# A change to a kernel

A Trainium2 kernel in raw Bass. Each change is traced through the code before it is run; then its result is given, and at the end why.

## The inputs

From the reference program:

~~~python
D_MODEL = 1024
BATCH = 1
SEQ = 512
DEPTH = 2
GRID_W = 64
CTX_LEN = 256
HEAD_DIM = 64
GROUP_W = D_MODEL // 4
A_HEADS = GROUP_W // HEAD_DIM
A_KV = A_HEADS // 2
B_HEADS = GROUP_W // HEAD_DIM
B_KV = B_HEADS // 2
F_CH = 64
F_GROUPS = GROUP_W // F_CH
R_HEADS = GROUP_W // HEAD_DIM
MIX_W = 4 * GROUP_W
Q_BLOCK = 128
WINDOW = 128
RET_CHUNK = 128
ROPE_THETA = 10000.0
FF_DIM = -(-8 * D_MODEL // (3 * 256)) * 256
ALPHA = (2.0 * DEPTH) ** 0.25
BETA = (8.0 * DEPTH) ** -0.25
NORM_EPS = 1e-6
NEG_INF = -1e30
F32 = jnp.float32
SPLITS = (A_HEADS * HEAD_DIM, A_KV * HEAD_DIM, A_KV * HEAD_DIM,
          B_HEADS * HEAD_DIM, B_KV * HEAD_DIM, B_KV * HEAD_DIM,
          F_GROUPS * F_CH,
          GROUP_W, GROUP_W, GROUP_W, GROUP_W)
SPLIT_IDX = tuple(int(i) for i in np.cumsum(SPLITS)[:-1])
IN_W = sum(SPLITS)
kernel_name = 'hybrid_parallel_group_dit_block'
_drawn_inputs = setup_inputs
def setup_inputs(seed: int = 0) -> dict:
    key = jax.random.key(seed)
    ks = jax.random.split(key, 20)
    D = D_MODEL
    def nrm(k, shape, s):
        return jax.random.normal(k, shape, F32) * s
    gamma0 = 1.0 - 2.0 ** (-5.0 - jnp.arange(R_HEADS, dtype=F32))
    decay_logit = jnp.log(gamma0 / (1.0 - gamma0))
    return {
        'x': nrm(ks[0], (BATCH, SEQ, D), 1.0),
        'c': nrm(ks[1], (BATCH, D), 1.0),
        'ctx': nrm(ks[2], (BATCH, CTX_LEN, D), 1.0),
        'c_ctx': nrm(ks[3], (D,), 1.0),
        'w_mod': nrm(ks[4], (DEPTH, D, 6 * D), 0.5 * D ** -0.5),
        'b_mod': nrm(ks[5], (DEPTH, 6 * D), 0.02),
        'w_in': nrm(ks[6], (DEPTH, D, IN_W), D ** -0.5),
        'a_q_norm': 1.0 + nrm(ks[7], (DEPTH, HEAD_DIM), 0.02),
        'a_k_norm': 1.0 + nrm(ks[8], (DEPTH, HEAD_DIM), 0.02),
        'b_sink': nrm(ks[9], (DEPTH, B_HEADS), 0.5),
        'f_mix': nrm(ks[10], (DEPTH, F_GROUPS, F_CH, F_CH), F_CH ** -0.5),
        'r_decay': decay_logit[None, None, :] + nrm(ks[11], (DEPTH, 2, R_HEADS), 0.05),
        'r_gn_w': 1.0 + nrm(ks[12], (DEPTH, GROUP_W), 0.02),
        'w_out': nrm(ks[13], (DEPTH, MIX_W, D), BETA * MIX_W ** -0.5),
        'ln1_w': 1.0 + nrm(ks[14], (DEPTH, D), 0.02),
        'ln1_b': nrm(ks[15], (DEPTH, D), 0.02),
        'w_gate_up': nrm(ks[16], (DEPTH, D, 2 * FF_DIM), D ** -0.5),
        'w_down': nrm(ks[17], (DEPTH, FF_DIM, D), BETA * FF_DIM ** -0.5),
        'ln2_w': 1.0 + nrm(ks[18], (DEPTH, D), 0.02),
        'ln2_b': nrm(ks[19], (DEPTH, D), 0.02),
    }
def setup_inputs(seed=0):
    import zlib
    import numpy as np
    out = dict(_drawn_inputs(seed))
    spreads = {}
    factors = {'ctx': 3.921,
     'c_ctx': 2.954,
     'b_mod': 5.306,
     'a_q_norm': 33.922,
     'a_k_norm': 29.09,
     'b_sink': 25.64,
     'r_gn_w': 51.831}
    for name, (base, spread) in spreads.items():
        noise = np.random.default_rng([zlib.crc32(name.encode()), seed]).standard_normal(out[name].shape)
        drawn = base * np.exp(spread * noise) if base else spread * noise
        out[name] = __import__('jax').numpy.asarray(drawn.astype(out[name].dtype))
    for name, factor in factors.items():
        out[name] = (out[name] * factor).astype(out[name].dtype)
    return out
~~~

## The kernel

This version passes the check below. Parts that the changes do not touch are left out, as marked.

~~~python
from contextlib import ExitStack
import numpy as np
import concourse.bass as bass
from concourse import mybir
ALU = mybir.AluOpType
ACT = mybir.ActivationFunctionType
F32 = mybir.dt.float32
R32 = mybir.dt.float32r
AX = mybir.AxisListType.X
P = 128
D = 1024
DEPTH = 2
CTX, SEQ = 256, 512
TOK = CTX + SEQ
NT = TOK // P
CT = CTX // P
HD = 64
# ... lines 18 to 51 left out
def tables():
    f = np.float32
    t = {"ident": np.eye(P, dtype=f)}
# ... lines 55 to 58 left out
    pos = np.arange(SEQ)
# ... lines 60 to 64 left out
    for name, a in (("rope_grid", grid), ("rope_seq", seq)):
        t[name] = a.reshape(SEQ // P, P, 2, HD).transpose(1, 0, 2, 3).astype(f)
    q, j = np.arange(P)[:, None], np.arange(P)[None, :]
    t["mask"] = np.stack([np.where(j >= q, 0, NEG), np.where(j <= q, 0, NEG)], 1).astype(f)
    t["delta"] = (np.arange(-384, 768)[None, :] - q).astype(f)
    a = 2 * np.pi * (np.outer(np.arange(HD), np.arange(HD)) % HD) / HD
    ch = np.zeros((P, 2, P))
    for g in range(2):
        s = slice(g * HD, g * HD + HD)
        ch[s, 0, s] = np.cos(a) / np.sqrt(HD)
        ch[s, 1, s] = -np.sin(a) / np.sqrt(HD)
    t["chan"] = ch.astype(f)
    for name, n in (("dft_lat", SEQ), ("dft_ctx", CTX)):
# ... lines 78 to 82 left out
def build(nc, x, c, ctx_in, c_ctx, w_mod, b_mod, w_in, a_q_norm, a_k_norm, b_sink, f_mix, r_decay,
          r_gn_w, w_out, ln1_w, ln1_b, w_gate_up, w_down, ln2_w, ln2_b, out):
    tab = {k: nc.inline_tensor(v, name="tab_" + k)[tuple(slice(None) for _ in v.shape)] for k, v in tables().items()}
    stack = ExitStack()
    with stack:
        base = (nc.sbuf_base + 63) // 64 * 64
        at = [base]
        def place(name, shape, dt=F32, offset=None):
            size = int(np.prod(shape[1:])) * 4
            if offset is None:
                offset = at[0]
                at[0] += (size + 31) // 32 * 32
            return nc.alloc_sbuf_tensor_at(name, shape, dt, offset=offset)
        X = place("resid", [P, NT, D])
# ... lines 97 to 106 left out
        PR = at[0]
# ... lines 108 to 110 left out
        qk_attn = {"A": place("qk_A", [P, 3, TOK], offset=PR), "B": place("qk_B", [P, 3, TOK], offset=PR + 12288)}
        v_attn = {"A": place("v_A", [P, NT, P], offset=PR + 9216), "B": place("v_B", [P, NT, P], offset=PR + 21504)}
        q_ret = place("q_ret", [P, 2, TOK], offset=PR + 24576)
        k_ret = place("k_ret", [P, 2, TOK], offset=PR + 30720)
        v_ret = place("v_ret", [P, NT, 256], offset=PR + 36864)
        gate_ret = place("gate_ret", [P, NT, 256], offset=PR + 43008)
        u_four = place("u_four", [P, 2, TOK], offset=PR + 49152)
        post = place("post", [P, 2, 512], offset=PR + 55296)
        rope_grid = place("rope_grid", [P, 4, 2, HD], offset=PR + 60160)
        pre = place("pre", [P, NT, 512], offset=BR)
        tmp1 = place("tmp1", [P, 512], offset=BR + 12288)
# ... lines 122 to 128 stand in the diff
        strip_ctx = place("strip_ctx", [P, 2, 640], offset=BR + 7168)
        decayed = place("decayed", [P, 2, 512], offset=BR + 12288)
        dft_lat = place("dft_lat", [P, 4, 2, 512], offset=PR)
        o_ret = place("o_ret", [P, NT, 256], offset=PR + 16384)
        g_mat = place("g_mat", [P, 2, 256], offset=PR + 22528)
# ... lines 134 to 140 stand in the diff
        silu_g = place("silu_g", [P, 2, TOK], offset=PR + 33792)
        hs_hi = place("hs_hi", [P, 3, TOK], R32, offset=PR + 39936)
        hs_lo = place("hs_lo", [P, 3, TOK], R32, offset=PR + 49152)
        xn = place("xn", [P, 2, D], offset=PR + 39936)
        hbuf = place("hbuf", [P, 2, D], offset=PR + 48128)
        bc = place("bc", [P, 4, D], offset=BR)
        mod_acc_ffn = place("mod_acc_ffn", [P, 2, 2, 512], offset=PR + 39936)
        mod_tmp_ffn = place("mod_tmp_ffn", [P, 512], offset=PR + 48128)
        ident = place("ident", [P, P])
        rope_seq = place("rope_seq", [P, 4, 2, HD])
# ... lines 151 to 153 left out
        qk_w = place("qk_w", [P, 2, HD])
        st = place("st", [P, NT, 34])
        c_row = place("c_row", [2 * KC, P], offset=PR)
        c_silu = place("c_silu", [P, 2, KC])
        mod_col = place("mod_col", [P, 4, KC, 2])
        ssq = place("ssq", [P, NT, 6])
        rms = place("rms", [P, NT, 6])
        sink = place("sink", [P, 4])
        nsink = place("nsink", [P, 4])
        lg_raw = place("lg_raw", [P, 8])
        lg = place("lg", [P, 3, 4])
        rowmax = place("rowmax", [P, 4])
        negmax = place("negmax", [P, 4])
        expsum = place("expsum", [P, 4])
# ... lines 168 to 177 stand in the diff
        ps = stack.enter_context(nc.psum_tensor("ps", [P, 8, 512], F32))
        sems = {}
        def sem(*name):
            key = "_".join(str(n) for n in name)
            if key not in sems:
                sems[key] = stack.enter_context(nc.semaphore(key))
            return sems[key]
# ... lines 185 to 195 left out
        def block_tiles(l, b):
            return tiles_of(l) if b in (2, 4) else ALL
        def pre_count(l, b, n):
            return sum(len(block_tiles(l, a)) for a in range(b)) + n + 1
# ... lines 200 to 217 left out
        for key in ORDER:
            for i, _ in enumerate(MOD_BLOCKS.get(key[1], ())):
# ... lines 220 to 225 left out
        def acc_wait(e, l, seg, p, n, nt, last_slot):
            if n == nt - 1:
                e.wait_ge(ring_used, last_slot + 1)
            else:
                need(e, seg + "_acc", l, p * (nt - 1) + n + 1)
# ... lines 231 to 247 left out
        def attn_items(l):
            items = []
            for g in "AB":
                for t in tiles_of(l):
# ... lines 252 to 255 left out
                    else:
                        keys = [0, 1] + [k for k in (t - 1, t, t + 1) if CT <= k < NT]
# ... lines 258 to 272 left out
        FILL_NO = {item: n for n, item in enumerate(i for l in range(DEPTH)
# ... lines 274 to 276 left out
        POOL_NO = {item: n for n, item in enumerate(i for i in FILL_NO if not on_vector(i))}
# ... lines 278 to 283 left out
        def signals(name, l):
            if isinstance(l, tuple):
                if name == "scale_plus_1":
                    return 1
                if name == "h_half":
                    return 0 if l == (DEPTH - 1, 2) else NT if l[0] == "pre" else 2
                if l[0] == "pre":
                    return 0 if name in ("var1", "sd1") else NT
                return len(tiles_of(l[0]))
            nt, blocks = len(tiles_of(l)), [len(block_tiles(l, b)) for b in range(5)]
            n_attn, n_ret, need_ctx = len(attn_items(l)), len(ret_items(l)), l < DEPTH - 1
            return {
                "win_acc": sum(blocks) - 5, "wout_acc": 2 * (nt - 1), "dn_acc": 4 * (nt - 1),
                "pre_ready": sum(blocks), "post_ready": sum(blocks[:4]), "qk_T": sum(blocks[:4]),
                "qk_read": sum(blocks[:4]), "ssq_ready": NT, "rms_sd": NT, "qkw_in": 32 if l == 0 else 64,
# ... lines 299 to 309 stand in the diff
            }[name]
        def need(e, name, l, n):
            before = NORMS[:NORMS.index(l)] if isinstance(l, tuple) else range(l)
            e.wait_ge(sem(name), n + sum(signals(name, k) for k in before))
        block = stack.enter_context(nc.Block())
        @block.sync
        def _(sp):
# ... lines 317 to 325 left out
            for l, seg in ORDER:
                u0 = UNIT0[(l, seg)]
                if seg in MOD_BLOCKS:
                    for i, b in enumerate(MOD_BLOCKS[seg]):
                        m = BLOCK0[(l, seg)] + i
                        if m >= 2:
                            sp.wait_ge(mod_out, sum(MOD_OUT[MOD_KEYS[m - 2]]))
# ... lines 333 to 363 left out
            for n, t in enumerate(LAT):
# ... lines 365 to 368 left out
        def _(pool):
            def split(g, par, j, n_hi):
                nc.gpsimd.tensor_scalar(ring_hi[:, g % RING, :], stage[:, par, j * 512:(j + 1) * 512], 1.0, 0.0,
                                        ALU.mult, ALU.add).then_inc(w_hi, 1)
                pool.wait_ge(w_hi, n_hi)
                nc.gpsimd.tensor_tensor(ring_lo[:, g % RING, :], stage[:, par, j * 512:(j + 1) * 512],
                                        ring_hi[:, g % RING, :].bitcast(F32), ALU.subtract).then_inc(w_ready, 1)
            def mod_terms(item, k):
# ... lines 377 to 384 left out
                nc.gpsimd.tensor_scalar(tmp if k else acc, stage[:, u % 2, (k % 4) * 512:(k % 4 + 1) * 512],
                                        c_silu[:, 1, k:k + 1], 0.0, ALU.mult, ALU.add).then_inc(mod_product, 1)
# ... lines 387 to 390 left out
            def pads(l):
                items, rets = attn_items(l), ret_items(l)
                need(pool, "qk_read", l, sum(len(block_tiles(l, b)) for b in range(4)))
                for a in range(2):
                    other = slice((1 - a) * HD, (1 - a) * HD + HD)
                    z = nc.gpsimd.memset(padded[other, 2 * a:2 * a + 2, :], 0.0)
                need(pool, "pre_ready", l, pre_count(l, 4, len(block_tiles(l, 4)) - 1))
                for a in range(2):
                    z = nc.gpsimd.memset(q_pad_ret[slice((1 - a) * HD, (1 - a) * HD + HD), a, :], 0.0)
                z.then_inc(sem("pad_zero"), 1)
# ... lines 401 to 403 left out
                for i, (g, t, h, _) in enumerate(items):
# ... lines 405 to 407 left out
                    nc.gpsimd.tensor_scalar(padded[rows, h, :], qk_attn[g][rows, h % 2, t * P:(t + 1) * P], 1.0, 0.0,
                                            ALU.mult, ALU.add).then_inc(sem("q_pad"), 1)
# ... lines 410 to 414 left out
                def ret_pad(h):
# ... lines 416 to 419 left out
                    nc.gpsimd.tensor_scalar(q_pad_ret[rows, h % 2, cols], q_ret[rows, h // 2, cols], 1.0, 0.0,
                                            ALU.mult, ALU.add).then_inc(sem("ret_q_pad"), 1)
# ... lines 422 to 430 left out
            def norm_low(key, n, t):
                c = slice(t * P, (t + 1) * P)
                need(pool, "h_hi", key, n + 1)
                nc.gpsimd.tensor_tensor(act_lo[:, :, c], hbuf[:, n % 2, :].rearrange("p (k t) -> p k t", k=KC),
                                        act_hi[:, :, c].bitcast(F32), ALU.subtract).then_inc(sem("act_ready"), 1)
# ... lines 436 to 467 left out
        def _(pe):
# ... lines 469 to 530 left out
            def transposes(key, n):
                need(pe, "xn_ready", key, n + 1)
                if n > 0:
                    need(pe, "h_ready", key, n)
                    if shared_modulation(key, n - 1):
                        nt = NT if key[0] == "pre" else len(tiles_of(key[0]))
# ... lines 537 to 541 left out
            def project(l):
# ... lines 543 to 545 left out
                def tpose(b, n, t):
# ... lines 547 to 553 left out
                    mm.then_inc(sem("qk_T"), 1)
# ... lines 555 to 666 left out
            def retention(l):
# ... lines 668 to 671 left out
                def scores(i):
                    h, s, lat = items[i]
                    cols = slice(CTX, TOK) if lat else slice(0, CTX)
                    need(pe, "ret_q_pad", l, h + 1)
# ... lines 676 to 682 left out
                def values(i):
# ... lines 684 to 689 left out
                    for a in queries:
                        col = (a if lat else 4 + a) * HD
                        mm = nc.tensor.matmul(ps[:, 2 + h % 2, col:col + HD], decayed[:, i % 2, a * P:(a + 1) * P],
                                              v_ret[:, s, h * HD:(h + 1) * HD], start=(first and a == 0),
# ... lines 694 to 706 left out
            def fourier(l):
# ... lines 708 to 719 left out
                for n, t in enumerate(tiles):
                    if n >= 2:
                        need(pe, "ab_ready", l, n - 1)
# ... lines 723 to 725 left out
                    mm.then_inc(sem("ab_done"), 1)
                need(pe, "ab_ready", l, len(tiles))
# ... lines 728 to 744 left out
                                                      start=(n == 0), stop=(n == 3))
                                n += 1
                        mm.then_inc(sem("four_done"), 1)
                for n, t in enumerate(tiles):
                    need(pe, "y_ret_ready", l, n + 1)
# ... lines 750 to 756 stand in the diff
                nt = len(tiles)
                key = (l, 1)
                g = SLOT0[(l, "wout")]
                need(pe, "y_lo", l, nt)
                need(pe, "four_lo", l, 4 if l < DEPTH - 1 else 2)
                pe.wait_ge(mod_out_read, mod_done(l, "modG"))
                for j in range(8):
                    pe.wait_ge(w_ready, g + 1)
                    for n, t in enumerate(tiles):
                        s = slice(t * P, (t + 1) * P)
                        mm = product(ps[:, t, :], act_hi[:, j, s], act_lo[:, j, s], ring_hi[:, g % RING, :],
                                     ring_lo[:, g % RING, :], j == 0, j == 7)
                        if n == nt - 1:
# ... lines 770 to 774 left out
            def last_pass(l, key, tiles, seg, p, g, m, left, ready):
                nt = len(tiles)
                for n, t in enumerate(tiles):
                    s = slice(t * P, (t + 1) * P)
                    if m == 8:
                        need(pe, seg + "_read", l, (p - 1) * nt + n + 1)
                    for j in range(8):
# ... lines 782 to 788 left out
                        if n == nt - 1:
# ... lines 790 to 794 left out
                if key != (DEPTH - 1, 2):
                    for n in range(max(nt - 4, 0), nt):
                        transposes(key, n)
            def gate_up(l, fh):
# ... lines 799 to 802 left out
                def chunk(g, f, i, slot_base, hid_base, first_pair):
# ... lines 804 to 806 left out
                    for j in range(4):
                        pe.wait_ge(w_ready, slot_base + j)
                        for q in range(2):
                            k = 2 * j + q
                            for gu in range(2):
                                w = slice(q * 256 + gu * P, q * 256 + (gu + 1) * P)
                                wh, wl = ring_hi[:, (g + j) % RING, w], ring_lo[:, (g + j) % RING, w]
                                for r in range(parts):
                                    o = ps[:, bank + 2 * gu + r, 0:width]
                                    s = slice(lo_col + r * width, lo_col + (r + 1) * width)
# ... lines 817 to 829 left out
            def down(l, fh):
                tiles = tiles_of(l)
                nt = len(tiles)
                for dh in range(2):
                    p = 2 * fh + dh
                    n_outer = 3 if p == 3 else HALF
                    for j in range(n_outer):
# ... lines 837 to 840 left out
                        for n, t in enumerate(tiles):
# ... lines 842 to 859 left out
            nc.tensor.transpose(ps[:, 0, 0:2 * KC], c_row[:, :], ident[0:2 * KC, 0:2 * KC]).then_inc(sem("c_T"), 1)
# ... lines 861 to 886 left out
        def _(act):
            a = nc.scalar
            def mod_segment(l, seg):
                for i, b in enumerate(MOD_BLOCKS[seg]):
                    m = BLOCK0[(l, seg)] + i
                    n, k = MOD_OUT[(l, seg, i)]
                    if m >= 2:
                        act.wait_ge(mod_out, sum(MOD_OUT[MOD_KEYS[m - 2]]))
# ... lines 895 to 905 left out
            def mod_rows(item, bank):
                l, seg, i = item
                m = BLOCK0[(l, seg)] + i
                act.wait_ge(mod_out, sum(MOD_OUT[MOD_KEYS[m - 2]]))
# ... lines 910 to 925 left out
            def norm_steps(key, tiles):
                last = key == (DEPTH - 1, 2)
                nt = len(tiles)
# ... lines 929 to 931 left out
                for step in range(nt + 5):
                    for s in (5, 4, 3, 2, 1):
# ... lines 934 to 938 left out
                        if s == 1 and key[0] != "pre":
                            need(act, "var1", key, n + 1)
                            a.activation(st[:, t, 14:15], st[:, t, 13:14], ACT.Sqrt, bias=eps[:, :]).then_inc(sem("sd1"), 1)
                        elif s == 2 and not last:
                            need(act, "var2", key, n + 1)
                            a.activation(st[:, t, 31:32], st[:, t, 30:31], ACT.Sqrt, bias=eps[:, :]).then_inc(sem("sd2"), 1)
                        elif s == 3 and not last:
# ... lines 946 to 948 left out
                            a.activation(xn[:, n % 2, :], X[:, t, :], ACT.Identity, bias=st[:, t, 33:34],
                                         scale=st[:, t, 32:33]).then_inc(sem("xn_ready"), 1)
                        elif s == 4 and not last:
# ... lines 952 to 954 left out
                            for k in range(4 if shared_modulation(key, n) else 0, KC):
                                ins = a.activation(hbuf[:, n % 2, k * P:(k + 1) * P], ps[:, 6 + k // 4, (k % 4) * P:(k % 4 + 1) * P],
                                                   ACT.Identity, bias=mod_col[:, 2 * which, k, stream:stream + 1],
                                                   scale=mod_col[:, 2 * which + 1, k, stream:stream + 1])
# ... lines 959 to 965 left out
            def project(l):
                tp = [0]
                def read_T(b, n, t):
                    need(act, "qk_T", l, tp[0] + 1)
                    src = ps[:, 6 + tp[0] % 2, :].rearrange("p (k t) -> p k t", t=P)
                    s = slice(t * P, (t + 1) * P)
# ... lines 972 to 980 left out
                for b in range(5):
                    if 0 < b < 4:
                        if b == 1:
                            for n, t in enumerate(ALL):
                                need(act, "ssq_ready", l, n + 1)
                                a.activation(rms[:, t, :], ssq[:, t, :], ACT.Sqrt, bias=eps[:, :], scale=1.0 / HD).then_inc(sem("rms_sd"), 1)
                        for n, t in enumerate(block_tiles(l, b - 1)):
                            read_T(b - 1, n, t)
                    tiles = block_tiles(l, b)
                    for n, t in enumerate(tiles):
                        if n == len(tiles) - 1:
                            act.wait_ge(ring_used, win_last_slot(l, b) + 1)
                        else:
                            need(act, "win_acc", l, sum(len(block_tiles(l, q)) - 1 for q in range(b)) + n + 1)
                        if 0 < b < 4:
                            need(act, "post_ready", l, pre_count(l, b - 1, len(block_tiles(l, b - 1)) - 1))
# ... lines 997 to 1005 left out
                        else:
                            ins = a.activation(gate_ret[:, t, :], acc[:, 0:256], ACT.Silu)
                        ins.then_inc(sem("pre_ready"), 1)
                for n, t in enumerate(block_tiles(l, 3)):
                    read_T(3, n, t)
            def attention(l):
                items = attn_items(l)
                total = len(items)
                def probabilities(i):
# ... lines 1015 to 1020 left out
                    if g == "B":
                        a.activation(expsink[:, i % 4:i % 4 + 1], negmax[:, i % 4:i % 4 + 1], ACT.Exp, bias=sink[:, h:h + 1])
                    a.activation(probs[:, i % 3, 0:n], flat[:, 0:n], ACT.Exp, bias=negmax[:, i % 4:i % 4 + 1], scale=0.125,
# ... lines 1024 to 1045 left out
                    if s >= 4 and (s - 4) % 4 == 3 and s - 4 < total:
                        out_hi((s - 4) // 4)
                    i, q = divmod(s, 8)
                    if q in (2, 4) and 0 < i <= len(fill):
                        (mod_rows if q == 2 else mod_columns)(fill[i - 1], 7)
            def retention(l):
# ... lines 1052 to 1071 stand in the diff
                    if need_ctx:
                        a.activation(o_ret[:, 0:CT, h * HD:(h + 1) * HD], src[:, 4:6, :], ACT.Copy, scale=0.125)
                    a.activation(o_ret[:, CT:NT, h * HD:(h + 1) * HD], src[:, 0:4, :], ACT.Copy, scale=0.125).then_inc(sem("o_ret_ready"), 1)
                strips(0)
                strips(1)
                fill = ret_fill(l)
# ... lines 1078 to 1084 left out
                            mod_columns(fill[h], 6)
            def fourier(l):
                need_ctx = l < DEPTH - 1
                tiles = tiles_of(l)
                need(act, "ret_scores", l, len(ret_items(l)))
                act.dma_start(gn_w[:, :], r_gn_w[l].partition_broadcast(P)).then_inc(sem("gn_in"), 16)
# ... lines 1091 to 1104 stand in the diff
                if need_ctx:
                    for ch in range(2):
                        need(act, "four_done", l, 2 + ch + 1)
                        a.activation(act_hi[:, 4 + ch, 0:CTX], ps[:, ch, 0:CTX], ACT.Copy).then_inc(sem("four_hi"), 1)
                for n, t in enumerate(tiles):
# ... lines 1110 to 1117 stand in the diff
            def gate_half(l, fh):
                width, parts = (384, 2) if l < DEPTH - 1 else (512, 1)
                lo_col = 0 if l < DEPTH - 1 else CTX
                g0 = SLOT0[(l, f"gu{fh}")]
                def chunk(e, done, free):
                    act.wait_ge(ring_used, done)
# ... lines 1124 to 1134 left out
            def down_hi(l, fh):
                cols = slice(0 if l < DEPTH - 1 else CTX, TOK)
# ... lines 1137 to 1143 left out
            act.dma_start(sel[:, :], tab["sel"]).then_inc(const_in, 16)
            act.dma_start(ident[:, :], tab["ident"]).then_inc(const_in, 16)
            act.dma_start(rope_seq[:, :, :, :], tab["rope_seq"]).then_inc(const_in, 16)
            act.dma_start(mask[:, :, :], tab["mask"]).then_inc(const_in, 16)
            act.dma_start(rope_grid[:, :, :, :], tab["rope_grid"]).then_inc(const_in, 16)
            act.dma_start(X[:, CT:NT, :], x[0].rearrange("(t p) d -> p t d", p=P)).then_inc(x_in, 16)
# ... lines 1150 to 1158 left out
            for l in range(DEPTH):
                tiles = tiles_of(l)
                nt = len(tiles)
                act.dma_start(qk_w[:, 0, :], a_q_norm[l].partition_broadcast(P)).then_inc(sem("qkw_in"), 16)
                act.dma_start(qk_w[:, 1, :], a_k_norm[l].partition_broadcast(P)).then_inc(sem("qkw_in"), 16)
                if l > 0:
                    act.dma_start(rope_grid[:, :, :, :], tab["rope_grid"]).then_inc(sem("qkw_in"), 16)
                    act.dma_start(rope_seq[:, :, :, :], tab["rope_seq"]).then_inc(sem("qkw_in"), 16)
                act.dma_start(sink[:, :], b_sink[l].partition_broadcast(P)).then_inc(sem("sink_in"), 16)
# ... lines 1168 to 1178 stand in the diff
                act.dma_start(chan[:, :, :], tab["chan"]).then_inc(sem("four_in"), 16)
                need(act, "mix_zero", l, 1)
                for g in range(4):
                    r = slice((g % 2) * HD, (g % 2) * HD + HD)
                    act.dma_start(mix_bd[r, g // 2, r], f_mix[l, g]).then_inc(sem("four_in"), 16)
# ... lines 1184 to 1191 left out
                for i, item in enumerate(ffn_fill(l)):
# ... lines 1193 to 1199 left out
        def _(dve):
            v = nc.vector
            step_no = [0]
            def link(ins):
                step_no[0] += 1
                ins.then_inc(sem("dve_step"), 1)
                dve.wait_ge(sem("dve_step"), step_no[0])
            raised = {}
            def done(ins, name):
                raised[name] = raised.get(name, 0) + 1
                ins.then_inc(sem(name), 1)
                dve.wait_ge(sem(name), raised[name])
            def low(dst, src, high):
                return v.tensor_tensor(dst, src, high.bitcast(F32), ALU.subtract)
            def residual(l, seg, p, n, t, nt, last_slot, half, fresh):
                acc_wait(dve, l, seg, p, n, nt, last_slot)
                y = ps[:, t, :]
                cols = slice(half * 512, half * 512 + 512)
                link(v.tensor_tensor(y, y, bc[:, 0 if t >= CT else 1, cols], ALU.mult))
                if fresh:
                    ins = v.scalar_tensor_tensor(X[:, t, cols], X[:, t, cols], ALPHA, y, ALU.mult, ALU.add)
                else:
                    ins = v.tensor_tensor(X[:, t, cols], X[:, t, cols], y, ALU.add)
                done(ins, seg + "_read")
            def half_stats(t, o, h):
                return v.bn_stats(st[:, t, o + 6 * h:o + 6 * h + 6], X[:, t, h * 512:(h + 1) * 512])
            def variance(t, o, signal):
                done(v.bn_aggr(st[:, t, o + 12:o + 14], st[:, t, o:o + 12]), signal)
            def norm_steps(key, tiles, first):
                last = key == (DEPTH - 1, 2)
                which = 0 if key[1] != 1 else 1
                if not last:
# ... lines 1232 to 1234 left out
                    done(v.tensor_scalar_add(mod_col[:, 2 * which + 1, :, :], mod_col[:, 2 * which + 1, :, :], 1.0), "scale_plus_1")
                for step in range(len(tiles) + 3):
                    for s in (3, 2, 1, 0):
# ... lines 1238 to 1241 left out
                        if s == 3 and not last and shared_modulation(key, n):
# ... lines 1243 to 1246 left out
                            for k in range(4):
                                ins = v.tensor_scalar(hbuf[:, n % 2, k * P:(k + 1) * P], ps[:, 6, k * P:(k + 1) * P],
                                                      mod_col[:, 2 * which + 1, k, stream:stream + 1],
                                                      mod_col[:, 2 * which, k, stream:stream + 1], ALU.mult, ALU.add)
                            done(ins, "h_half")
                        if s == 0 and first:
                            first(n, t)
                            link(half_stats(t, 0, 1))
                            variance(t, 0, "var1")
                        elif s == 1:
                            if first:
                                need(dve, "sd1", key, n + 1)
                                link(v.reciprocal(st[:, t, 15:16], st[:, t, 14:15]))
                                if n == 0:
                                    need(dve, "norm_in", key[0], 32 * key[1])
                                link(v.scalar_tensor_tensor(X[:, t, :], X[:, t, :], st[:, t, 12:13], bc[:, 2, :],
                                                            ALU.subtract, ALU.mult))
                                ins = v.scalar_tensor_tensor(X[:, t, :], X[:, t, :], st[:, t, 15:16], bc[:, 3, :],
                                                             ALU.mult, ALU.add)
# ... lines 1266 to 1277 left out
            def project(l):
# ... lines 1279 to 1283 left out
                def rotate(dst, src, heads, grid, t):
# ... lines 1285 to 1293 left out
                    for s in range(2):
                        ins = v.tensor_tensor(t5[:, :, :, s, :], s5[:, :, :, 1 - s, :],
# ... lines 1296 to 1302 left out
                def arrange(b, n, t):
# ... lines 1304 to 1308 left out
                    if b == 0:
# ... lines 1310 to 1317 left out
                        ins = v.tensor_tensor(dst[:, 256:384].rearrange("p (h d) -> p h d", d=HD),
                                              tmp1[:, 256:384].rearrange("p (h d) -> p h d", d=HD),
                                              qk_w[:, 1:2, :].to_broadcast([P, 2, HD]), ALU.mult)
                        if lat:
                            link(ins)
# ... lines 1323 to 1337 left out
                    done(ins, "post_ready")
                    tp[0] += 1
                need(dve, "qkw_in", l, 32 if l == 0 else 64)
                for b in range(4):
                    tiles = block_tiles(l, b)
                    if b == 0:
                        for n, t in enumerate(tiles):
                            need(dve, "pre_ready", l, n + 1)
                            link(v.tensor_tensor(tmp2[:, 0:384], pre[:, t, 0:384], pre[:, t, 0:384], ALU.mult))
                            done(v.reduce_sum(ssq[:, t, :], tmp2[:, 0:384].rearrange("p (h d) -> p h d", d=HD), AX), "ssq_ready")
                    for n, t in enumerate(tiles):
                        need(dve, "pre_ready", l, pre_count(l, b, n))
                        arrange(b, n, t)
            def mod_terms(item, k):
# ... lines 1352 to 1358 left out
                for o in range(2 if on_vector(item) else 1):
# ... lines 1360 to 1362 left out
                    else:
                        ins = v.scalar_tensor_tensor(acc, w, c_k, acc, ALU.mult, ALU.add)
                done(ins, "mod_partial")
            def attention(l):
# ... lines 1367 to 1369 left out
                def maxima(i):
# ... lines 1371 to 1373 left out
                    m = slice(i % 4, i % 4 + 1)
                    link(v.reduce_max(rowmax[:, m], flat[:, 0:len(keys) * P], AX))
                    if g == "A":
                        ins = v.tensor_scalar_mul(negmax[:, m], rowmax[:, m], -0.125)
                    else:
                        ins = v.tensor_scalar(negmax[:, m], rowmax[:, m], -0.125, nsink[:, h:h + 1], ALU.mult, ALU.min)
                    done(ins, "neg_ready")
                def read_T(i):
# ... lines 1382 to 1386 left out
                    done(v.tensor_copy(probs_T[:, i % 2, 0:n], ps[:, 4, 0:n]), "probs_T_ready")
                def output(i):
                    g, t, h, keys = items[i]
                    m = slice(i % 4, i % 4 + 1)
                    q = i // 4
                    if g == "B":
                        link(v.tensor_tensor(expsum[:, m], expsum[:, m], expsink[:, m], ALU.add))
                    link(v.reciprocal(rden[:, m], expsum[:, m]))
# ... lines 1395 to 1397 left out
                    done(v.tensor_scalar_mul(o_attn[:, q % 2, h * HD:(h + 1) * HD], ps[:, 6, 0:HD],
                                        rden[:, m]), "o_read")
                def out_low(q):
                    g, t, _, _ = items[4 * q]
                    need(dve, "o_hi", l, q + 1)
                    ch = 0 if g == "A" else 2
                    c = slice(t * P, (t + 1) * P)
                    done(low(act_lo[:, ch:ch + 2, c], ps[:, 7, 256:512].rearrange("p (k t) -> p k t", t=P),
# ... lines 1406 to 1411 stand in the diff
                    if s < total:
                        maxima(s)
                    if 2 <= s < total + 2:
                        read_T(s - 2)
                    if 3 <= s < total + 3:
# ... lines 1417 to 1422 left out
            def retention(l):
                items = ret_items(l)
                per = len(items) // 4
                def strip_arg(h):
                    link(v.tensor_scalar_mul(strip[:, h % 2, :], delta[:, 0:896], lg[:, 0, h:h + 1]))
                    done(v.scalar_tensor_tensor(strip[:, h % 2, :], delta[:, 0:896], lg[:, 1, h:h + 1], strip[:, h % 2, :],
                                           ALU.mult, ALU.min), "strip_arg")
                def strip_end(h):
                    need(dve, "strip_exp", l, 3 * (h + 1))
                    v.tensor_tensor(strip[:, h % 2, 384:512], strip[:, h % 2, 384:512], ident[:, :], ALU.add)
                    done(v.tensor_tensor(strip_ctx[:, h % 2, :], strip_ctx[:, h % 2, :], ctx_part[:, :], ALU.add), "strip_ready")
                def decays(h):
                    need(dve, "strip_ready", l, h + 1)
                    for i in range(per * h, per * (h + 1)):
                        _, s, lat = items[i]
                        need(dve, "ret_scores", l, i + 1)
                        if i >= 2:
                            need(dve, "ret_values", l, i - 1)
                        n = SEQ if lat else CTX
                        if lat and s < CT:
                            d = strip_ctx[:, h % 2, P - P * s:P - P * s + n]
                        else:
                            k = s - CT if lat else s
                            d = strip[:, h % 2, 384 - P * k:384 - P * k + n]
                        done(v.tensor_tensor(decayed[:, i % 2, 0:n], ps[:, i % 2, 0:n], d, ALU.mult), "decayed_ready")
# ... lines 1448 to 1463 stand in the diff
                strip_arg(3)
                decays(2)
                strip_end(3)
                decays(3)
# ... lines 1468 to 1497 stand in the diff
                    src, c = (ps[:, 6 + ch, :], slice(CTX, TOK)) if n < 2 else (ps[:, ch, 0:CTX], slice(0, CTX))
                    done(low(act_lo[:, 4 + ch, c], src, act_hi[:, 4 + ch, c]), "four_lo")
                for n, t in enumerate(tiles):
                    need(dve, "y_hi", l, n + 1)
# ... lines 1502 to 1509 stand in the diff
                def chunk(e, j, ready):
                    need(dve, "silu_ready", l, ready)
                    pat = dict(r=parts)
                    done(v.tensor_tensor(hid[:, j, lo_col:TOK].rearrange("p (r n) -> p r n", **pat),
                                    silu_g[:, e, lo_col:TOK].rearrange("p (r n) -> p r n", **pat),
                                    ps[:, 4 * e + 2:4 * e + 2 + parts, 0:width], ALU.mult), "hid_ready")
# ... lines 1516 to 1520 left out
            def down_low(l, fh):
                tiles = tiles_of(l)
                nt = len(tiles)
                cols = slice(0 if l < DEPTH - 1 else CTX, TOK)
                def lows(p, js):
                    for j in js:
                        hi_, lo_ = hid_slot(p, j)
                        need(dve, "hid_hi", l, p * HALF + j + 1)
                        done(low(lo_[:, cols], hid[:, j, cols], hi_[:, cols]), "hid_split")
# ... lines 1530 to 1532 left out
                for n, t in enumerate(tiles):
                    residual(l, "dn", p, n, t, nt, dn_slot(l, p, HALF - 1), 0, fh == 0)
                    if fh == 1:
                        link(half_stats(t, 0, 0))
                lows(p + 1, range(2, HALF))
                if fh == 0:
                    for n, t in enumerate(tiles):
                        residual(l, "dn", p + 1, n, t, nt, dn_slot(l, p + 1, HALF - 1), 1, True)
            link(v.memset(pick[:, :, :], 0.0))
            for o in range(2):
                v.memset(pick[:, o, o:o + 1], 1.0)
            done(v.memset(eps[:, :], EPS), "eps_ready")
# ... lines 1545 to 1548 left out
            for l in range(DEPTH):
                tiles = tiles_of(l)
                nt = len(tiles)
# ... lines 1552 to 1557 left out
                for n, t in enumerate(tiles):
                    residual(l, "wout", 0, n, t, nt, last, 0, True)
                    link(half_stats(t, 0, 0))
                def first_1(n, t):
                    residual(l, "wout", 1, n, t, nt, last + 8, 1, True)
                    need(dve, "wout_read", l, nt + n + 1)
                def first_2(n, t):
                    residual(l, "dn", 3, n, t, nt, dn_slot(l, 3, HALF - 1), 1, False)
                    need(dve, "dn_read", l, 3 * nt + n + 1)
# ... lines 1567 to 1575 left out
_OUTS = [((1, SEQ, D), "float32")]
def kernel(**inputs):
# ... lines 1578 to 1587 left out
    for i, (shape, dtype) in enumerate(_OUTS):
# ... lines 1589 to 1594 left out
~~~

## The check

Each version is built for the chip and then run in the instruction-level simulator with its race detector on. The run must end, and the outputs must be finite and agree with the reference within bounds. A version can fail by a data race, a semaphore race, a deadlock, NaN or inf, wrong values, a read of memory that it has not written, or a refusal by the build. The simulator fills memory that was never written with NaN and refuses most reads of bytes that still belong to an earlier tile. The race detector takes semaphore waits and drains, with what follows from them, as order. Queue order serves between TensorE's matmuls and transposes, except in the row-tile case below; on another engine it does not order a compute instruction's write after an earlier compute instruction's read, whatever the distance. It also counts as data races, when nothing orders them, two engines on one PSUM bank and 32-partition quadrant, reads included; two matmuls from different row tiles of one tiling mode into one bank and quadrant; and two Pool instructions in which different Q7 cores both read or both write the same 16 partitions, the cores being counted from each operand's start partition. A wait on an engine's compute instruction covers its earlier compute instructions. Most reads of SBUF or PSUM bytes last written under another tensor's name are refused, padding included.

## Change 1, to the kernel above

~~~diff
--- before.py
+++ after.py
@@ -122,7 +122,7 @@
         tmp2 = place("tmp2", [P, 512], offset=BR + 14336)
         probs = place("probs", [P, 3, TOK], offset=BR)
         probs_T = place("probs_T", [P, 2, TOK], offset=BR + 9216)
-        o_attn = place("o_attn", [P, 2, 256], offset=PR + 55296)
+        o_attn = place("o_attn", [P, 2, 256], offset=PR + 60160)
         delta = place("delta", [P, 1152], offset=PR + 55296)
         ctx_part = place("ctx_part", [P, 640], offset=PR + 60160)
         strip = place("strip", [P, 2, 896], offset=BR)
@@ -134,7 +134,10 @@
         dft_ctx = place("dft_ctx", [P, 2, 2, 256], offset=HI_END - 2 * TOK * 4)
         chan = place("chan", [P, 2, P], offset=LO_END - 2048)
         mix_bd = place("mix_bd", [P, 2, P], offset=LO_END - 1024)
-        y_ret = place("y_ret", [P, 2, 256], offset=PR + 30720)
+        gst = place("gst", [P, NT, 4, 6], offset=PR + 24576)
+        gmv = place("gmv", [P, NT, 4, 2], offset=PR + 25152)
+        gsd = place("gsd", [P, NT, 4], offset=PR + 25344)
+        grs = place("grs", [P, NT, 4], offset=PR + 25440)
         gn_w = place("gn_w", [P, 256], offset=PR + 32768)
         four_ab = place("four_ab", [P, NT, 512], offset=BR)
         hid = place("hid", [P, HALF, TOK], offset=PR)
@@ -168,10 +171,6 @@
         expsink = place("expsink", [P, 4])
         rden = place("rden", [P, 4])
         eps = place("eps", [P, 1])
-        gst = place("gst", [P, 2, 4, 6])
-        gmv = place("gmv", [P, 2, 4, 2])
-        gsd = place("gsd", [P, 2, 4])
-        grs = place("grs", [P, 2, 4])
         sel = place("sel", [3, 2])
         pick = place("pick", [P, 2, 2])
         assert at[0] <= nc.sbuf_usable_end, at[0]
@@ -299,11 +298,11 @@
                 "scores_ready": n_attn, "neg_ready": n_attn, "probs_ready": n_attn, "probs_T_done": n_attn,
                 "probs_T_ready": n_attn, "probs_T2_ready": sum(len(i[3]) > 4 for i in attn_items(l)),
                 "values_done": n_attn, "o_read": n_attn, "o_T": 2 * nt, "o_hi": 2 * nt, "o_T_lo": 2 * nt,
-                "sink_in": 16, "lg_in": 16, "lg_exp": 1, "pad_zero": 1, "q_pad": n_attn, "ret_q_pad": 4, "lg_ln": 1, "delta_in": 16,
+                "sink_in": 16, "lg_in": 16, "lg_exp": 1, "pad_zero": 1, "q_pad": n_attn, "ret_q_pad": 4, "lg_ln": 1, "lg_set": 1, "delta_in": 16,
                 "ret_scores": n_ret, "decayed_ready": n_ret, "ret_values": n_ret, "o_ret_ready": 4,
                 "strip_arg": 4, "strip_exp": 12, "strip_ready": 4,
                 "four_in": 16 * (7 if need_ctx else 6), "gn_in": 16, "mix_zero": 1, "g_done": 1, "g_ready": 1,
-                "ab_done": nt, "ab_ready": nt, "gvar": nt, "gsd": nt, "y_ret_ready": nt, "y_T": nt, "y_hi": nt,
+                "ab_done": nt, "ab_ready": nt, "gvar": 1, "gsd": 1, "y_ret_ready": nt, "y_T": nt, "y_hi": nt,
                 "y_lo": nt, "four_done": 4 if need_ctx else 2, "four_hi": 4 if need_ctx else 2,
                 "four_lo": 4 if need_ctx else 2, "norm_in": 64, "silu_ready": 2 * HALF, "hid_ready": 2 * HALF,
                 "hid_hi": 4 * HALF, "hid_split": 4 * HALF, "wout_read": 2 * nt, "dn_read": 4 * nt,
@@ -750,7 +749,7 @@
                     if n >= 2:
                         need(pe, "y_lo", l, n - 1)
                     for k in range(2):
-                        mm = nc.tensor.transpose(ps[:, 4 + n % 2, k * P:(k + 1) * P], y_ret[:, n % 2, k * P:(k + 1) * P], ident[:, :])
+                        mm = nc.tensor.transpose(ps[:, 4 + n % 2, k * P:(k + 1) * P], o_ret[:, t, k * P:(k + 1) * P], ident[:, :])
                     mm.then_inc(sem("y_T"), 1)
             def mix_out(l):
                 tiles = tiles_of(l)
@@ -1052,20 +1051,17 @@
                 items = ret_items(l)
                 per = len(items) // 4
                 need_ctx = l < DEPTH - 1
-                need(act, "lg_in", l, 16)
-                a.activation(lg_raw[:, :], lg_raw[:, :], ACT.Exp, scale=-1.0).then_inc(sem("lg_exp"), 1)
-                need(act, "lg_exp", l, 1)
-                a.activation(lg_raw[:, :], lg_raw[:, :], ACT.Ln, bias=1.0).then_inc(sem("lg_ln"), 1)
+                need(act, "lg_set", l, 1)
                 def strips(h):
                     if h >= 2:
                         need(act, "decayed_ready", l, per * (h - 1))
-                    need(act, "strip_arg", l, h + 1)
-                    a.activation(strip[:, h % 2, :], strip[:, h % 2, :], ACT.Exp).then_inc(sem("strip_exp"), 1)
                     a.activation(strip_ctx[:, h % 2, :], delta[:, 512:1152], ACT.Exp, scale=lg[:, 0, h:h + 1]).then_inc(sem("strip_exp"), 1)
                     if h >= 1:
                         need(act, "strip_ready", l, h)
                     a.activation(ctx_part[:, :], delta[:, 384:1024], ACT.Exp, scale=lg[:, 1, h:h + 1],
                                  bias=lg[:, 2, h:h + 1]).then_inc(sem("strip_exp"), 1)
+                    need(act, "strip_arg", l, h + 1)
+                    a.activation(strip[:, h % 2, :], strip[:, h % 2, :], ACT.Exp).then_inc(sem("strip_exp"), 1)
                 def head_out(h):
                     need(act, "ret_values", l, per * (h + 1))
                     src = ps[:, 2 + h % 2, :].rearrange("p (t v) -> p t v", v=HD)
@@ -1091,14 +1087,11 @@
                 need(act, "g_done", l, 1)
                 a.activation(g_mat[:, :, :], ps[:, 4, :].rearrange("p (c n) -> p c n", c=2), ACT.Copy).then_inc(sem("g_ready"), 1)
                 need(act, "ret_values", l, len(ret_items(l)))
-                def group_sd(n):
-                    need(act, "gvar", l, n + 1)
-                    a.activation(gsd[:, n % 2, :], gmv[:, n % 2, :, 1], ACT.Sqrt, bias=eps[:, :]).then_inc(sem("gsd"), 1)
-                group_sd(0)
-                group_sd(1)
                 for n, t in enumerate(tiles):
                     need(act, "ab_done", l, n + 1)
                     a.activation(four_ab[:, t, :], ps[:, 4 + (n + 1) % 2, :], ACT.Copy).then_inc(sem("ab_ready"), 1)
+                need(act, "gvar", l, 1)
+                a.activation(gsd[:, 0:len(tiles), :], gmv[:, 0:len(tiles), :, 1], ACT.Sqrt, bias=eps[:, :]).then_inc(sem("gsd"), 1)
                 for ch in range(2):
                     need(act, "four_done", l, ch + 1)
                     a.activation(act_hi[:, 4 + ch, CTX:TOK], ps[:, 6 + ch, :], ACT.Copy).then_inc(sem("four_hi"), 1)
@@ -1110,8 +1103,6 @@
                     need(act, "y_T", l, n + 1)
                     a.activation(act_hi[:, 6:8, t * P:(t + 1) * P], ps[:, 4 + n % 2, 0:256].rearrange("p (k t) -> p k t", t=P),
                                  ACT.Copy).then_inc(sem("y_hi"), 1)
-                    if n + 2 < len(tiles):
-                        group_sd(n + 2)
             def load_norm(l, w, b):
                 act.dma_start(bc[:, 2, :], w[l].partition_broadcast(P)).then_inc(sem("norm_in"), 16)
                 act.dma_start(bc[:, 3, :], b[l].partition_broadcast(P)).then_inc(sem("norm_in"), 16)
@@ -1168,11 +1159,16 @@
                 act.dma_start(lg_raw[:, :], r_decay[l].rearrange("a b -> (a b)").partition_broadcast(P)).then_inc(sem("lg_in"), 16)
                 project(l)
                 need(act, "sink_in", l, 16)
+                need(act, "lg_in", l, 16)
+                a.activation(lg_raw[:, :], lg_raw[:, :], ACT.Exp, scale=-1.0).then_inc(sem("lg_exp"), 1)
+                need(act, "lg_exp", l, 1)
+                a.activation(lg_raw[:, :], lg_raw[:, :], ACT.Ln, bias=1.0).then_inc(sem("lg_ln"), 1)
                 need(act, "post_ready", l, pre_count(l, 3, NT - 1))
+                need(act, "qk_T", l, sum(len(block_tiles(l, b)) for b in range(4)))
+                act.dma_start(delta[:, :], tab["delta"]).then_inc(sem("delta_in"), 16)
                 attention(l)
                 need(act, "values_done", l, len(attn_items(l)))
                 need(act, "o_T", l, 2 * nt)
-                act.dma_start(delta[:, :], tab["delta"]).then_inc(sem("delta_in"), 16)
                 act.dma_start(dft_lat[:, :, :, :], tab["dft_lat"]).then_inc(sem("four_in"), 16)
                 if l < DEPTH - 1:
                     act.dma_start(dft_ctx[:, :, :, :], tab["dft_ctx"]).then_inc(sem("four_in"), 16)
@@ -1406,6 +1402,10 @@
                         act_hi[:, ch:ch + 2, c]), "o_T_lo")
                 need(dve, "pre_ready", l, pre_count(l, 4, len(block_tiles(l, 4)) - 1))
                 done(v.memset(mix_bd[:, :, :], 0.0), "mix_zero")
+                need(dve, "lg_ln", l, 1)
+                v.tensor_scalar_mul(lg[:, 0, :], lg_raw[:, 0:4], -1.0)
+                v.tensor_copy(lg[:, 1, :], lg_raw[:, 4:8])
+                done(v.tensor_scalar_mul(lg[:, 2, :], lg_raw[:, 4:8], -float(SEQ + P)), "lg_set")
                 need(dve, "sink_in", l, 16)
                 link(v.tensor_scalar_mul(nsink[:, :], sink[:, :], -1.0))
                 for s in range(total + 5):
@@ -1448,16 +1448,12 @@
                         if i // 8 < len(fill):
                             mod_terms(fill[i // 8], i % 8)
                 fill = ret_fill(l)
-                need(dve, "lg_ln", l, 1)
-                v.tensor_scalar_mul(lg[:, 0, :], lg_raw[:, 0:4], -1.0)
-                v.tensor_copy(lg[:, 1, :], lg_raw[:, 4:8])
-                link(v.tensor_scalar_mul(lg[:, 2, :], lg_raw[:, 4:8], -float(SEQ + P)))
                 need(dve, "delta_in", l, 16)
                 strip_arg(0)
+                strip_end(0)
                 strip_arg(1)
-                strip_end(0)
+                decays(0)
                 strip_end(1)
-                decays(0)
                 strip_arg(2)
                 decays(1)
                 strip_end(2)
@@ -1468,30 +1464,28 @@
             def fourier(l):
                 need_ctx = l < DEPTH - 1
                 tiles = tiles_of(l)
-                def group_norm(n):
-                    t = tiles[n]
-                    e = n % 2
-                    v.tensor_tensor(gate_ret[:, t, :], gate_ret[:, t, :], gn_w[:, :], ALU.mult)
-                    for h in range(4):
-                        ins = v.bn_stats(gst[:, e, h, :], o_ret[:, t, h * HD:(h + 1) * HD])
+                def group_norm():
+                    for n, t in enumerate(tiles):
+                        v.tensor_tensor(gate_ret[:, t, :], gate_ret[:, t, :], gn_w[:, :], ALU.mult)
+                        for h in range(4):
+                            ins = v.bn_stats(gst[:, n, h, :], o_ret[:, t, h * HD:(h + 1) * HD])
                     link(ins)
-                    for h in range(4):
-                        ins = v.bn_aggr(gmv[:, e, h, :], gst[:, e, h, :])
+                    for n in range(len(tiles)):
+                        for h in range(4):
+                            ins = v.bn_aggr(gmv[:, n, h, :], gst[:, n, h, :])
                     done(ins, "gvar")
-                    need(dve, "gsd", l, n + 1)
-                    link(v.reciprocal(grs[:, e, :], gsd[:, e, :]))
-                    if n >= 2:
-                        need(dve, "y_T", l, n - 1)
-                    for h in range(4):
-                        c = slice(h * HD, (h + 1) * HD)
-                        ins = v.tensor_scalar(y_ret[:, e, c], o_ret[:, t, c], gmv[:, e, h, 0:1], grs[:, e, h:h + 1],
-                                              ALU.subtract, ALU.mult)
-                    link(ins)
-                    done(v.tensor_tensor(y_ret[:, e, :], y_ret[:, e, :], gate_ret[:, t, :], ALU.mult), "y_ret_ready")
+                    need(dve, "gsd", l, 1)
+                    link(v.reciprocal(grs[:, 0:len(tiles), :], gsd[:, 0:len(tiles), :]))
+                    for n, t in enumerate(tiles):
+                        for h in range(4):
+                            c = slice(h * HD, (h + 1) * HD)
+                            ins = v.tensor_scalar(o_ret[:, t, c], o_ret[:, t, c], gmv[:, n, h, 0:1], grs[:, n, h:h + 1],
+                                                  ALU.subtract, ALU.mult)
+                        link(ins)
+                        done(v.tensor_tensor(o_ret[:, t, :], o_ret[:, t, :], gate_ret[:, t, :], ALU.mult), "y_ret_ready")
                 need(dve, "gn_in", l, 16)
                 need(dve, "o_ret_ready", l, 4)
-                group_norm(0)
-                group_norm(1)
+                group_norm()
                 for n in range(4 if need_ctx else 2):
                     need(dve, "four_hi", l, n + 1)
                     ch = n % 2
@@ -1502,8 +1496,6 @@
                     c = slice(t * P, (t + 1) * P)
                     done(low(act_lo[:, 6:8, c], ps[:, 4 + n % 2, 0:256].rearrange("p (k t) -> p k t", t=P),
                         act_hi[:, 6:8, c]), "y_lo")
-                    if n + 2 < len(tiles):
-                        group_norm(n + 2)
             def up_half(l, fh):
                 width, parts = (384, 2) if l < DEPTH - 1 else (512, 1)
                 lo_col = 0 if l < DEPTH - 1 else CTX
~~~

### Trace

1. The hunks in order.
- `o_attn` moves from PR+55296 to PR+60160.
- `y_ret` goes; `gst`, `gmv`, `gsd`, `grs` become per-tile tensors at PR+24576 to PR+25536, and their old small placements go.
- `signals`: `lg_set` is added; `gvar` and `gsd` become 1 per layer.
- PE y transposes read `o_ret[:, t]` into banks 4 and 5.
- ACT `retention`: Exp and Ln of `lg_raw` leave, a wait on `lg_set` enters; inside `strips` the `strip` Exp and its `strip_arg` wait go last.
- ACT `fourier`: one `gsd` Sqrt after the `ab` loop.
- ACT layer body: Exp and Ln before attention, a `qk_T` wait, and the `delta` DMA before attention.
- DVE: `lg` is set in attention; strip order changes; `group_norm` runs once over all tiles, in place in `o_ret`.

2. `o_attn` occupies 2·256·4 = 2048 bytes, PR+60160 to PR+62208, exactly `rope_grid`. Does a rotation still read `rope_grid` when `o_attn` is written? Both are on DVE, and `done(ins, "post_ready")` waits for each arranged tile, so all rotations precede attention. `ctx_part` (2560 bytes at the same start) is written by ACT in retention. ACT has met `need(act, "o_T", l, 2 * nt)`, the end of PE's reads of `o_attn`. In layer 1 `rope_grid` is reloaded with a `qkw_in` count that DVE waits for. Closed.

3. `delta` has 1152·4 = 4608 bytes, PR+55296 to PR+59904, over `post` (4096 bytes at the same start). Could the early DMA overwrite `post` while it is read? Before the DMA, ACT waits for the last `post_ready` of blocks 0 to 3 and for the full `qk_T` count, so PE has finished its transposes of `post`. `o_attn` no longer overlaps. The write side closes. The placement of `padded` is in left-out lines and is not judged.

4. Small statistics: `gst` is 6·4·6·4 = 576 bytes to PR+25152; `gmv` 192 to 25344; `gsd` 96 to 25440; `grs` 96 to 25536. They lie in `q_ret` (PR+24576 to 30720). Pool reads `q_ret` in `ret_pad`. DVE's first `bn_stats` follows `need(dve, "o_ret_ready", l, 4)`. That follows ACT's `ret_values` wait, PE's scores, and PE's `ret_q_pad` wait. The Pool reads are therefore over. `g_mat` ends at PR+24576, so it does not overlap. Reads go only to the first `len(tiles)` rows (6, then 4), each written under the new names. Closed.

5. `lg` path. ACT waits `lg_in`, runs Exp, waits `lg_exp`, runs Ln and signals `lg_ln`. DVE in attention waits `lg_ln`, makes three writes to disjoint `lg` rows, and `done(..., "lg_set")` covers all three. ACT waits `lg_set` before using `lg` as scale or bias. In layer 1 the rewrite of `lg` comes after DVE met all 12 `strip_exp` of layer 0, so the old reads are finished. The `lg_raw` reload follows ACT's layer-0 `lg_set` wait. DVE blocks on nothing later than Ln, which ACT issues right after `project`. Closed without a cycle.

6. Who reads `delta`, and after which wait? The DMA is `act.dma_start(delta[:, :], tab["delta"]).then_inc(sem("delta_in"), 16)`. The printed wait on it is DVE's `need(dve, "delta_in", l, 16)` in `retention`, directly before `strip_arg(0)`. In the old `strips`, ACT first waited `need(act, "strip_arg", l, h + 1)`. DVE raises `strip_arg` only after meeting `delta_in`, so this ordered ACT's reads behind the DMA.

7. The new `strips(0)`: with h = 0 the `h >= 2` wait is skipped. The next instruction is `a.activation(strip_ctx[:, h % 2, :], delta[:, 512:1152], ACT.Exp, scale=lg[:, 0, h:h + 1])`. Then, with the `h >= 1` wait skipped, comes `ctx_part` from `delta[:, 384:1024]`. Only afterwards does ACT reach `need(act, "strip_arg", l, h + 1)`. Does another wait bring `delta_in`?
- `lg_set` is raised by DVE in attention, before its retention code and so before its `delta_in` wait.
- `values_done` and `o_T` are raised by PE during attention; the DVE work they rest on also precedes the retention wait.
- `mix_zero` is raised by DVE in attention before `lg_set`.
ACT issued the DMA itself, but the Trainium skill on DMA says the ordering available is the completion semaphore: only the full increment shows that the data landed. Being on the issuing queue, or a whole attention phase earlier, is no order. The DMA write of `delta` columns 384 to 1151 and two ACT reads are left unordered.

8. Left-out lines of the ACT body (1184 to 1191) stand between the `mix_bd` DMAs and the later work. No printed ACT line waits on `delta_in`, and the change adds none. The printed body of `retention` runs from its `lg_set` wait to `strips(0)` with no such wait. The finding is a race in layer 0, present whatever the simulated timing.

9. Remaining strip order. For h = 0, DVE does `strip_arg(0)`, then `strip_end(0)` on `strip_exp` 3; ACT raises two counts early and the third after `strip_arg` 1. For h = 1, `ctx_part` waits `strip_ready` 1, already raised. For h = 2, `strip_ctx` waits the head-0 `decayed_ready` count, and DVE issues `strip_arg(2)` after `decays(0)`. No cycle arises. By h = 1, ACT has met `strip_arg` 1, so its later `delta` reads are ordered; only the two first reads are bare in each layer. The early write of `strip_ctx` at BR+7168 over `probs` and `probs_T` follows `values_done`, so PE has finished with them.

10. Group norm. All `bn_stats` are linked, then all `bn_aggr`, then `gvar` is raised once. ACT reaches its `gvar` wait after the `ab` loop, which waits on `ab_done` from PE; the printed lines show no DVE dependence there. ACT writes `gsd`, and DVE waits for it and links the reciprocal. Each tile's four in-place `tensor_scalar` writes are linked before the gate product, and `y_ret_ready` is waited on. PE reads `o_ret[:, t]` after `y_ret_ready` n + 1; no later DVE write touches that tile in this stage, so the removed `y_T` wait is not missed. Banks 4 and 5 keep the `y_lo` n − 1 guard and the full `ab_ready` wait. All operands are fp32 in SBUF on engines that may read them. Closed.

11. Ranking: the only fault found is the bare read of `delta` by ACT in `strips(0)`. The bytes have probably landed by then, so values could well be right, but the race detector counts waits and not elapsed time. It should report the DMA write against the ACT read in layer 0. The remaining doubt is a `delta_in` wait among the left-out ACT lines. The forecast is a data race.

Verdict before the run: it fails with a data race (chance of passing: 5 in 100).

### Result

The version failed with a data race.

~~~text
RaceCondition: Single-core race (core 0)
READ(delta_75) without proper synchronization with prior op WRITE(delta_75) that updates delta_in to 16, but this READ only waited on delta_in >= 0. The prior op is SDMA packets on HWDGE queue of Activation (qActDynamicHW) engines 0,1,2,3,4,5,6,7,8,9,10,11,12,13,14,15 (#13 on engine 0).
Prior Instruction I-11530 : ACT DMACopy wait:S[qk_T]>=24 out=[dt.float32@delta_75_set:[[1152, 128], [1, 1152]]] in=[dt.float32@tab_delta_set:[[1152, 128], [1, 1152]]] queue=qActDynamicHW mode=Copy oob_is_err=True cce_op=AluOpType.bypass single_packet=False ant_dge_precooked=True  update:S[delta_in]+=16
Current Instruction I-11833 : ACT Activation wait:S[lg_set]>=1 out=[dt.float32@strip_ctx_78_set:[[1280, 128], [1, 640]]] in=[dt.float32@delta_75_set+512:[[1152, 128], [1, 640]], 0, dt.float32@lg_116_set:[[12, 128], [1, 1]], 0] func=ActivationFunctionType.Exp  update:S[strip_exp]++1
~~~

## Trying a fix

Steps 6 and 7 found this fault. I-11530 is the `delta` DMA adding 16 to `delta_in`; I-11833 is the `strip_ctx` Exp of `strips(0)`, which waits only `lg_set`. ACT needs its own `delta_in` wait before `strips(0)`; that also orders the `ctx_part` read of `delta[:, 384:1024]`.

~~~diff
--- before.py
+++ after.py
@@ -1053,4 +1053,5 @@
                 need_ctx = l < DEPTH - 1
                 need(act, "lg_set", l, 1)
+                need(act, "delta_in", l, 16)
                 def strips(h):
                     if h >= 2:
~~~

The full count now precedes every ACT read of `delta`, in both layers. ACT issued that DMA before attention, so the wait cannot form a cycle, and `signals` already holds 16 per layer. The main risk is a later fault hidden until now, such as an overlap in left-out lines or an order lost when `delta_in` stopped following `values_done`; DVE probably waits for PE's values before its own outputs. A pass is likely. Chance of passing: 84 in 100.

The patched version passed the check.

The pass confirms that the wait on `delta_in` closes the reported race and, in the simulator, that no second fault was hidden; the patched version was not run on a chip. The patch cures the fault. It gives up no part of the change: the DMA still starts before attention, and the two first Exps still precede the `strip_arg` wait. Directly before `strips(0)` would serve equally.

## Why change 1 failed

The deciding rule is on the DMA page of the Trainium skill: only the full increment of 16 means that all data landed, and the issuing engine's queue gives no order. Before the change, the `strip_arg` wait ahead of these reads protected them, because DVE raises it only after meeting `delta_in`.

On a chip the read is equally unguarded and could take stale bytes. With all of attention in between the DMA would likely have landed (not run).

The trace in hindsight. Steps 6 and 7 decided it, and they hold: the race reported is on the first read that step 7 named.

The numbers recount: `gst` 576 bytes, `gmv` 192, `gsd` and `grs` 96 each, ending at PR+25536; `delta` 4608 bytes, ending at PR+59904.

Steps 7 and 8 rested partly on left-out ACT lines; the message settles that doubt, since none of them waits on `delta_in` before that read. Step 3 did not judge `padded`, whose placement is in left-out lines. Step 9 calls `strip_ready` 1 already raised when ACT reaches `ctx_part` for h = 1. Nothing guarantees that: DVE raises it in `strip_end(0)`, after `strip_exp` 3, and ACT may have to wait. ACT has issued all three of those Exps by then, so the conclusion that no cycle arises stands. The patched version, which differs from the failing one by the added wait alone, settles for the simulator the new places, the strip order and the single group norm.

To carry over. When a wait is moved below a read to start work sooner, list every completion that the wait carried indirectly through another engine, here a DMA that the reading engine itself had issued, and find another wait for each one that the read needs and that nothing else orders before it.
